# A change to a kernel

A Trainium2 kernel in Tile. Each change is traced through the code before it is run; then its result is given, and at the end why.

## The inputs

From the reference program:

~~~python
D_MODEL = 1024
BATCH = 1
SEQ = 512
DEPTH = 2
GRID_W = 64
CTX_LEN = 256
NA_HEADS = 8
HEAD_DIM = 64
NA_WIDTH = NA_HEADS * HEAD_DIM
WIN_H = 8
WIN_W = 16
SG_GROUPS = 4
SG_CHUNK = 128
SG_WIDTH = 512
D_FF = 2816
ROPE_THETA = 10000.0
EPS = 1e-6
N_MOD = 9
Q0, K0, V0 = 0, NA_WIDTH, 2 * NA_WIDTH
U0 = 3 * NA_WIDTH
VS0 = U0 + SG_WIDTH
G0 = VS0 + SG_WIDTH
IN_COLS = G0 + 2 * D_MODEL
kernel_name = "hybrid_na_gmlp_macaron_dit"
_drawn_inputs = setup_inputs
def setup_inputs(seed: int = 0) -> dict:
    key = jax.random.key(seed)
    ks = jax.random.split(key, 24)
    f32 = jnp.float32
    nrm = lambda k, shape, s: jax.random.normal(k, shape, f32) * s
    D, L = D_MODEL, DEPTH
    return {
        "x": nrm(ks[0], (BATCH, SEQ, D), 1.0),
        "c": nrm(ks[1], (BATCH, D), 1.0),
        "ctx": nrm(ks[2], (BATCH, CTX_LEN, D), 1.0),
        "c_ctx": nrm(ks[3], (D,), 1.0),
        "w_ada": nrm(ks[4], (L, D, N_MOD * D), 0.5 * D ** -0.5),
        "b_ada": nrm(ks[5], (L, N_MOD * D), 0.02),
        "norm_g": 1.0 + nrm(ks[6], (L, 3, D), 0.02),
        "w_ff1_up": nrm(ks[7], (L, D, 2 * D_FF), D ** -0.5),
        "w_ff1_down": nrm(ks[8], (L, D_FF, D), D_FF ** -0.5),
        "w_in": nrm(ks[9], (L, D, IN_COLS), D ** -0.5),
        "b_gate": nrm(ks[10], (L, 2 * D), 0.02),
        "rpb": nrm(ks[11], (L, NA_HEADS, 2 * WIN_H - 1, 2 * WIN_W - 1), 0.1),
        "ln_v_g": 1.0 + nrm(ks[12], (L, SG_WIDTH), 0.02),
        "ln_v_b": nrm(ks[13], (L, SG_WIDTH), 0.02),
        "w_s": nrm(ks[14], (L, SG_GROUPS, SG_CHUNK, SG_CHUNK), 0.5 * SG_CHUNK ** -0.5),
        "b_s": 1.0 + nrm(ks[15], (L, SG_GROUPS, SG_CHUNK), 0.02),
        "w_pa": nrm(ks[16], (L, NA_WIDTH, D), NA_WIDTH ** -0.5),
        "w_pb": nrm(ks[17], (L, SG_WIDTH, D), SG_WIDTH ** -0.5),
        "w_o": nrm(ks[18], (L, D, D), D ** -0.5),
        "w_ff2_up": nrm(ks[19], (L, D, 2 * D_FF), D ** -0.5),
        "w_ff2_down": nrm(ks[20], (L, D_FF, D), D_FF ** -0.5),
        "final_g": 1.0 + nrm(ks[21], (D,), 0.02),
    }
def setup_inputs(seed=0):
    import zlib
    import numpy as np
    out = dict(_drawn_inputs(seed))
    spreads = {}
    factors = {'ctx': 2.846,
     'norm_g': 7.295,
     'b_gate': 8.0,
     'rpb': 34.573,
     'ln_v_g': 31.945,
     'ln_v_b': 29.703,
     'b_s': 8.0,
     'final_g': 7.608}
    for name, (base, spread) in spreads.items():
        noise = np.random.default_rng([zlib.crc32(name.encode()), seed]).standard_normal(out[name].shape)
        drawn = base * np.exp(spread * noise) if base else spread * noise
        out[name] = __import__('jax').numpy.asarray(drawn.astype(out[name].dtype))
    for name, factor in factors.items():
        out[name] = (out[name] * factor).astype(out[name].dtype)
    return out
~~~

## The kernel

This version passes the check below. Parts that the changes do not touch are left out, as marked.

~~~python
import numpy as np
import concourse.bacc as bacc
import concourse.bass as bass
import concourse.tile as tile
from concourse import mybir
from concourse.bass_utils import run_bass_kernel_spmd
F32 = mybir.dt.float32
F32R = mybir.dt.float32r
AF = mybir.ActivationFunctionType
ALU = mybir.AluOpType
P = 128
D = 1024
KD = D // P
DEPTH = 2
NX = 512
NC = 256
T = NX + NC
# ... lines 18 to 20 left out
HD = 64
WIN_W = 16
F = 2816
NF = F // P
EPS = 1e-6
N_MOD = 9
MAINS = ((0, 4), (4, 4), (8, 4), (12, 4), (16, 4))
LAST = (20, 2)
# ... lines 29 to 35 stand in the diff
ROT = 8
EVERY = (2, 3)
LAG_T = 2
LEAD = 3
# ... lines 40 to 53 stand in the diff
HALVES = ((0, 256), (256, 256))
EVEN = ((0, H), (H, H))
LAT = (0, NX)
BOTH = (CTX, LAT)
C_ADA = 0
C_NORM = DEPTH * N_MOD * KD
C_GATE = C_NORM + DEPTH * 3 * KD
# ... lines 61 to 74 left out
def rope_tables():
    lat, _, _ = token_order()
# ... lines 77 to 109 left out
def layout(inp):
# ... lines 111 to 117 left out
    d["condb"] = np.broadcast_to(cond.T.reshape(2, 1, D), (2, P, D))
# ... lines 119 to 128 left out
    for l in range(DEPTH):
        for n in ("1", "2"):
            u = cols_units(a[f"w_ff{n}_up"][l])
            up.append(np.stack([u[:NF], u[NF:]], 1).reshape(2 * NF, P, D))
# ... lines 133 to 153 left out
    d["bt"] = np.concatenate([bias_layout(a["rpb"][l]) for l in range(DEPTH)], 0)
# ... lines 155 to 158 left out
    d["rope"] = rope_tables().reshape(P, 1024)
# ... lines 160 to 164 left out
class Unit:
    __slots__ = ("src", "n", "split", "raw", "hi", "lo")
    def __init__(self, src, n, split=True):
        self.src, self.n, self.split = src, n, split
        self.raw = self.hi = self.lo = None
    def loads(self):
# ... lines 171 to 187 stand in the diff
        self.at = {id(u): i for i, u in enumerate(units)}
        self.first_load, self.last_step = {}, {}
        for i, (u, _) in enumerate(self.load_of):
            self.first_load.setdefault(id(u), i)
        for i, (u, name) in enumerate(self.step_of):
            self.last_step[id(u), name] = i
        self.loaded = self.done = self.used = 0
        self.raw_live = self.w_live = 0
    def tile(self):
        return self.pool.tile([P, 1024], F32R, tag="wq", bufs=self.n_w, name="wq")
    def split(self, src, hi, lo, eng):
        self.nc.scalar.copy(out=hi, in_=src)
# ... lines 200 to 211 stand in the diff
        }[name]()
# ... lines 213 to 224 stand in the diff
            u.raw[0] = None
            self.raw_live -= 1
# ... lines 227 to 244 stand in the diff
        self.done += 1
        return True
    def next_load(self):
        if self.loaded == len(self.load_of) or self.raw_live >= self.room:
            return False
        u, i = self.load_of[self.loaded]
        raw = self.pool.tile([P, 1024], F32, tag="wraw", bufs=self.n_raw, name="wraw")
        if isinstance(u, Pair):
            self.nc.sync.dma_start(out=raw, in_=u.src[i])
            u.raw.append(raw)
        else:
            self.nc.sync.dma_start(out=raw[:, :u.n], in_=u.src[:, :u.n])
            u.raw = raw
        self.raw_live += 1
        self.loaded += 1
        return True
    def advance(self, most=1):
        while True:
            moved = most > 0 and self.next_step()
            most -= moved
            if not (self.next_load() or moved):
                return
    def until(self, u, name):
        at = self.last_step[id(u), name]
        self.advance(max(0, at + 1 - self.done))
        assert self.done > at, "weights not resident"
    def take(self, units):
        for u in units:
            assert u is self.units[self.used], "weights out of order"
            self.used += 1
            if isinstance(u, Unit):
                if u.split:
                    self.until(u, None)
                else:
                    self.advance(0)
                    assert u.raw is not None, "weights not resident"
    def drop(self, units):
# ... lines 282 to 288 stand in the diff
        self.advance(0)
    def drop_quarter(self, u, name):
        u.q[name] = None
        self.w_live -= 1
class Core:
    def __init__(self, nc, tc, pools, A):
        self.nc, self.tc, self.A = nc, tc, A
        self.const, self.wts, self.big, self.tmp, self.psum, self.dram = pools
        self.region_of, self.pool = None, None
        self.tasks = []
        self.side = []
        self.side2 = []
        self.side3 = []
# ... lines 302 to 307 stand in the diff
    def ps(self, name="ps"):
        return self.psum.tile([P, 512], F32, tag="ps", bufs=8, name=name)
    def sm(self, n, name, bufs=4):
        return self.tmp.tile([P, n], F32, tag=name, bufs=bufs, name=name)
# ... lines 312 to 319 stand in the diff
                cm = self.tc.tile_pool(name=name, bufs=1, reuse_waits="tile")
                self.pool = (cm, cm.__enter__())
            self.region_of = name
        return self.pool and self.pool[1]
    def task(self, units, gen, own=False):
        self.tasks.append((units, gen, own))
# ... lines 326 to 331 stand in the diff
                    next(side[0])
                except StopIteration:
                    side.pop(0)
    def drain(self):
        while self.side or self.side2:
            self.step()
    def later(self, make):
        self.side2.append(make())
        return
# ... lines 341 to 347 stand in the diff
            else:
                self.stream.take(us)
            for n in gen() or ():
                for _ in range(1 if n is None else n):
                    self.step()
                self.stream.advance(0 if self.hold else 1)
            self.stream.drop(us)
        self.drain()
        self.region(None)
    def mm3(self, out, groups, w, xs, first, last):
# ... lines 358 to 360 left out
        for g, (o, n) in enumerate(groups):
            nc.tensor.matmul(out[g][:, :n], lhsT=wh, rhs=xh[:, o:o + n], start=first, stop=False)
            nc.tensor.matmul(out[g][:, :n], lhsT=wh, rhs=xl[:, o:o + n], start=False, stop=False)
        for g, (o, n) in enumerate(groups):
            nc.tensor.matmul(out[g][:, :n], lhsT=wl, rhs=xh[:, o:o + n], start=False, stop=last)
    def block(self, out, groups, unit, ks, xs, every=4):
        n = len(ks)
        for i in range(n):
            w = (unit.hi[:, ks[i]:ks[i] + P], unit.lo[:, ks[i]:ks[i] + P])
            self.mm3(out, groups, w, xs[i], i == 0, i == n - 1)
            if (i + 1) % every == 0 and i + 1 < n:
                yield
    def setup(self):
        nc, A, const = self.nc, self.A, self.const
        self.cond = const.tile([P, 16], F32, name="cond")
        nc.scalar.dma_start(out=self.cond, in_=A["cond"].rearrange("p k c -> p (k c)"))
        eye = const.tile([P, P + 2], F32, name="eye")
        nc.scalar.dma_start(out=eye, in_=A["eye"])
        self.eye, self.sel2 = eye[:, :P], eye[:, P:]
        self.cols = const.tile([P, C_ALL], F32, name="cols")
        nc.scalar.dma_start(out=self.cols, in_=A["cols"])
        self.ones = const.tile([P, P], F32, name="ones")
        nc.vector.memset(self.ones, 1.0)
        self.silu_c = const.tile([P, 16], F32, name="silu_c")
# ... lines 385 to 391 left out
        self.scale1 = const.tile([P, KD], F32, name="scale1")
        nc.vector.tensor_scalar(
            out=self.scale1, in0=self.cols[:, C_ADA + KD:C_ADA + 2 * KD], scalar1=1.0, scalar2=None, op0=ALU.add
# ... lines 395 to 400 left out
        self.mods = [const.tile([P, N_MOD, 2, KD], F32, name=f"mods{l}") for l in range(DEPTH)]
        self.xs = self.dram.tile([KD, P, T], F32, name="xs")
        self.half_gate = const.tile([P, DEPTH * 16], F32, name="half_gate")
    def setup_late(self):
        nc = self.nc
        nc.vector.tensor_scalar(
            out=self.half_gate, in0=self.cols[:, C_GATE:C_GATE + DEPTH * 16], scalar1=0.5, scalar2=None, op0=ALU.mult
        )
    def tables(self):
        nc = self.nc
        pool = self.region("A")
        self.bt = [pool.tile([P, 1024], F32, tag=f"bt{i}", name="bt") for i in range(2)]
        self.rope = pool.tile([P, 1024], F32, name="rope")
        nc.sync.dma_start(out=self.rope, in_=self.A["rope"])
# ... lines 415 to 423 stand in the diff
        for c in range(2):
            self.nc.scalar.activation(out=self.condb[c], in_=self.condb[c], func=AF.Silu)
    def ada_units(self, l, idx):
        nc = self.nc
        m = self.mods[l][:, idx]
        conds = (0,) if l == DEPTH - 1 and idx >= 5 else (0, 1)
        def part(d, unit):
            for c in conds:
                if c:
                    yield
                nc.vector.scalar_tensor_tensor(
                    out=self.products, in0=unit.raw, scalar=1.0, in1=self.condb[c], op0=ALU.mult, op1=ALU.mult,
                    accum_out=m[:, c, d:d + 1],
                )
            self.stream.drop([unit])
            if d == KD - 1:
# ... lines 440 to 446 stand in the diff
        def post():
            b = self.cols[:, C_ADA + (l * N_MOD + idx) * KD:][:, :KD]
            for c in conds:
                nc.vector.tensor_tensor(out=m[:, c], in0=m[:, c], in1=b, op=ALU.add)
            if idx % 3 == 1:
                g = self.cols[:, C_NORM + (l * 3 + idx // 3) * KD:][:, :KD]
                for c in conds:
                    nc.vector.scalar_tensor_tensor(
                        out=m[:, c], in0=m[:, c], scalar=1.0, in1=g, op0=ALU.add, op1=ALU.mult
                    )
            if idx % 3 == 2:
                for c in conds:
                    nc.vector.tensor_scalar(out=m[:, c], in0=m[:, c], scalar1=0.5, scalar2=None, op0=ALU.mult)
        units = [Unit(self.A["ada"][(l * N_MOD + idx - 2) * KD + d], 1024, split=False) for d in range(KD)]
        return [((l, idx), ([u], lambda d=d, u=u: start(d, u), True)) for d, u in enumerate(units)]
    def extras(self, n):
        self.owed += n
        while self.owed >= 1:
            self.owed -= 1
            if self.extra:
                self.task(*self.extra.pop(0)[1])
    def require(self, l, idx):
        while self.extra and self.extra[0][0] <= (l, idx):
            self.task(*self.extra.pop(0)[1])
        def rest():
            while self.side3 and (l, idx) not in self.made:
                self.step()
        self.task([], rest)
    def mod(self, l, idx, d, grp):
        assert (l, idx) in self.made, (l, idx)
        return self.mods[l][:, idx, int(grp[0] >= NX), d:d + 1]
    @staticmethod
    def parts(grp):
        o, n = grp
        cut = min(max(NX - o, 0), n)
        return [(a, m, a - o) for a, m in ((o, cut), (o + cut, n - cut)) if m]
    def square(self, box, d, grp, eng=None, merge=True):
# ... lines 484 to 488 left out
        else:
            eng.tensor_tensor(out=sq, in0=x, in1=x, op=ALU.mult)
# ... lines 491 to 493 left out
        else:
            self.nc.gpsimd.tensor_tensor(out=sums[-1], in0=sums[-1], in1=sq, op=ALU.add)
    def rowsum(self, box, grp):
        n = grp[1]
        ps = self.ps("ss")
        tiles = box.pop(("sq", grp))
        for i, sq in enumerate(tiles):
            j = i % 4
            self.nc.tensor.matmul(
                ps[32 * j:32 * j + 32, :n], lhsT=self.ones[:, :32], rhs=sq, start=i < 4, stop=i + 4 >= len(tiles),
# ... lines 504 to 506 left out
    def rstd(self, box, grp, waits=(1, 1, 1), keep=False):
# ... lines 508 to 510 left out
        for _ in range(waits[0]):
# ... lines 512 to 515 left out
        for _ in range(waits[1]):
# ... lines 517 to 529 left out
        for _ in range(waits[2]):
# ... lines 531 to 542 left out
    def norm(self, l, i, box, h, grp, waits=(1, 1, 1), keep=False):
# ... lines 544 to 550 left out
        for d in range(KD + lag):
            if d < KD:
                us[d] = self.t3("nu")[:, :n]
                for p in self.parts(grp):
                    a, m, at = p
                    nc.vector.scalar_tensor_tensor(
                        out=us[d][:, at:at + m], in0=self.x[d][:, a:a + m], scalar=self.mod(l, 3 * i + 1, d, p),
                        in1=r[:, at:at + m], op0=ALU.mult, op1=ALU.mult,
# ... lines 559 to 564 left out
            if d >= lag:
                e = d - lag
                for p in self.parts(grp):
                    a, m, at = p
                    nc.vector.scalar_tensor_tensor(
                        out=hl[e][:, a:a + m], in0=us[e][:, at:at + m], scalar=self.mod(l, 3 * i, e, p),
                        in1=hh[e][:, a:a + m].bitcast(F32), op0=ALU.add, op1=ALU.subtract,
# ... lines 572 to 576 left out
    def combine(self, h):
        nc = self.nc
        hh, hl = h
        pool = self.region("F")
        tile = lambda name: pool.tile([P, T], F32R, tag="tw", bufs=3 * KQ, name=name)
        sub = lambda out, x, y: nc.vector.tensor_tensor(out=out, in0=x, in1=y, op=ALU.subtract)
        t = self.t = {"t42": [], "t3": [], "t1": []}
        lo, hi = slice(0, H), slice(H, T)
        for k in range(KQ):
            b = []
            for d in (k, k + KQ):
                b.append(self.t3("hb"))
                nc.gpsimd.tensor_tensor(out=b[-1], in0=hh[d].bitcast(F32), in1=hl[d].bitcast(F32), op=ALU.add)
            yield
            u, v = b
            sub(u[:, lo], u[:, hi], u[:, lo])
            sub(u[:, hi], v[:, hi], u[:, hi])
            sub(v[:, hi], v[:, hi], u[:, lo])
            sub(v[:, lo], v[:, lo], v[:, hi])
# ... lines 596 to 599 left out
                t["t3"].append((tile("t3h"), tile("t3l")))
            c = slice((k % 2) * H, (k % 2) * H + H)
            self.parted(u[:, hi], *(x[:, c] for x in t["t3"][-1]))
            t["t1"].append(u)
            yield
    def parted(self, src, hi, lo):
        self.nc.scalar.copy(out=hi, in_=src)
        self.nc.vector.tensor_tensor(out=lo, in0=src, in1=hi.bitcast(F32), op=ALU.subtract)
    def settle(self, h):
        while self.side2:
            self.step()
        for k, u in enumerate(self.t["t1"]):
            self.parted(u[:, :H], h[0][k][:, H:], h[1][k][:, H:])
        self.t["t1"] = None
    def operand(self, h, name, k):
        if name == "t3":
            tiles, o = self.t["t3"][k // 2], (k % 2) * H
        elif name in ("t2", "t4"):
            tiles, o = self.t["t42"][k], H * (name == "t2")
        else:
            row, o = {"b11": (k, 0), "t1": (k, H), "b21": (k + KQ, 0), "b22": (k + KQ, H)}[name]
            tiles = h[0][row], h[1][row]
# ... lines 622 to 627 stand in the diff
            wh, wl = w[:, k * P:(k + 1) * P], w[:, 512 + k * P:512 + (k + 1) * P]
            xh, xl = self.operand(h, other, k)
            nc.tensor.matmul(ps[:, :H], lhsT=wh, rhs=xh, start=first and k == 0, stop=False, skip_group_check=True)
            nc.tensor.matmul(ps[:, :H], lhsT=wh, rhs=xl, start=False, stop=False, skip_group_check=True)
            nc.tensor.matmul(
                ps[:, :H], lhsT=wl, rhs=xh, start=False, stop=last and k == KQ - 1, skip_group_check=True
            )
        self.stream.drop_quarter(pair, name)
    def new_h(self):
        return [self.t3("hh", F32R) for _ in range(KD)], [self.t3("hl", F32R) for _ in range(KD)]
    def split(self, name, src, grps):
        nc = self.nc
        hi = self.t3(name + "h", F32R)
        lo = self.t3(name + "l", F32R)
        o, n = grps[0][0], sum(g[1] for g in grps)
        nc.scalar.copy(out=hi[:, o:o + n], in_=src[:, o:o + n])
        nc.vector.tensor_tensor(
            out=lo[:, o:o + n], in0=src[:, o:o + n], in1=hi[:, o:o + n].bitcast(F32), op=ALU.subtract
        )
        return hi, lo
    def residual(self, l, idx, d, grp, ps):
        for p in self.parts(grp):
            o, n, at = p
            self.nc.vector.scalar_tensor_tensor(
                out=self.x[d][:, o:o + n], in0=ps[:, at:at + n], scalar=self.mod(l, idx, d, p), in1=self.x[d][:, o:o + n],
                op0=ALU.mult, op1=ALU.add,
            )
    def close(self, l, idx, units, xs, groups, box, after):
        ks = len(xs)
        def gen():
            left = list(units)
            self.nc.scalar.activation(out=self.sm(16, "nw")[:, :1], in_=self.ones[:, :1], func=AF.Sqrt)
            for gi, grp in enumerate(groups):
                if gi:
                    after(gi - 1)
                for d in range(KD):
                    ps = self.ps()
                    for k in range(ks):
                        i, c = divmod(d * ks + k, KD)
                        u = units[i]
                        if gi == 0 and u in left:
                            left.remove(u)
                            self.stream.take([u])
                        w = (u.hi[:, c * P:(c + 1) * P], u.lo[:, c * P:(c + 1) * P])
                        self.mm3([ps], [grp], w, xs[k](), k == 0, k == ks - 1)
                        if gi == len(groups) - 1 and c == KD - 1:
                            self.stream.drop([u])
                    self.residual(l, idx, d, grp, ps)
                    self.square(box, d, grp)
                    if gi == len(groups) - 1 and d >= HOLD:
                        self.hold = True
                    yield 2
            after(len(groups) - 1)
        self.task(units, gen, own=True)
    def opening(self, blocks, groups, h, done):
        def gen():
            out = [{} for _ in blocks]
            left = list(blocks)
            for gi, grp in enumerate(groups):
                self.drain_to(1 - gi)
                for o in out:
                    o[grp] = o[groups[0]][:, grp[0]:] if gi and groups == HALVES else self.ps()
                pairs = [(bi, k) for bi in range(len(blocks)) for k in range(KD)]
                pairs.sort(key=(lambda p: p[1]) if gi else (lambda p: (p[0] > 1, p[1])))
                for i, (bi, k) in enumerate(pairs):
                    u = blocks[bi]
                    if u in left:
                        left.remove(u)
                        self.stream.take([u])
                    self.mm3([out[bi][grp]], [grp], (u.hi[:, k * P:(k + 1) * P], u.lo[:, k * P:(k + 1) * P]),
# ... lines 698 to 700 left out
            self.stream.drop(blocks)
            done([[o[g] for g in ((groups[0],) if groups == HALVES else sorted(groups))] for o in out])
        self.task(blocks, gen, own=True)
    def drain_to(self, n):
        while len(self.side) > n:
            self.step()
    def ffn(self, l, f, groups, hbox, hgroups, xgroups, box, after, start=False):
        A = self.A
# ... lines 709 to 715 stand in the diff
        def act(j, out, grps):
            nc = self.nc
            s = self.t3("s")
            for gi, (o, n) in enumerate(grps):
                nc.scalar.activation(out=s[:, o:o + n], in_=out[0][gi][:, :n], func=AF.Silu)
                nc.vector.tensor_tensor(out=s[:, o:o + n], in0=s[:, o:o + n], in1=out[1][gi][:, :n], op=ALU.mult)
            g[j] = self.split("g", s, groups)
        def up_pair(j):
            nc = self.nc
            pair = ups[j][0]
            def gen():
                h = hbox["h"]
                if j == j0:
                    self.settle(h)
                self.stream.take([pair])
                x, y, z = self.ps("px"), self.ps("py"), self.ps("pz")
                c, e, s = self.t3("ce"), self.t3("ce"), self.t3("s")
                left, right = slice(0, H), slice(H, T)
                add = lambda out, p, t: nc.vector.tensor_tensor(out=out, in0=p[:, :H], in1=t, op=ALU.add)
                silu = lambda t: nc.scalar.activation(out=t, in_=t, func=AF.Silu)
                copy = lambda out, p: nc.scalar.copy(out=out, in_=p[:, :H])
                self.seven(pair, "a11", "b11", x, True, False, h)
                copy(c[:, left], x)
# ... lines 739 to 748 stand in the diff
                yield
                self.seven(pair, "s3", "t3", x, False, False, h)
                add(e[:, right], x, e[:, left])
# ... lines 752 to 767 stand in the diff
            def gen(u):
                grps = hgroups if seven and not start else groups
                ps = [self.ps() for _ in grps]
                yield from self.block(ps, grps, u, [k * P for k in range(KD)], list(zip(*hbox["h"])), UP_EVERY)
                out.append(ps)
                if len(out) == 2:
                    act(j, out, grps)
# ... lines 775 to 781 stand in the diff
                outs[1].append(out[2])
            self.opening(ups[0] + ups[1][:1], hgroups, lambda: hbox["h"], done)
        def begin():
            nc = self.nc
            blocks = ups[0] + ups[1][:1]
            held = {}
            def load(d):
                held[d] = [self.t3("ch") for _ in range(3)]
# ... lines 790 to 792 left out
            def raw(d):
                ch = held.pop(d)
# ... lines 795 to 805 left out
            def fin(d):
                ps, t = held.pop(d)
# ... lines 808 to 811 left out
                nc.vector.tensor_scalar(
                    out=self.mods[0][:, 0, :, d], in0=ps[:, 256:258], scalar1=self.cols[:, C_ADA + d:C_ADA + d + 1],
                    scalar2=None, op0=ALU.add,
                )
                nc.vector.tensor_scalar(
                    out=self.mods[0][:, 1, :, d], in0=ps[:, 258:260], scalar1=self.scale1[:, d:d + 1],
                    scalar2=self.cols[:, C_NORM + d:C_NORM + d + 1], op0=ALU.add, op1=ALU.mult,
                )
            def gen():
                stream = self.stream
                load(0)
                stream.room = 1
                stream.advance(0)
                load(1)
                stream.room = 2
                stream.advance(0)
                for d in range(KD):
                    for grp in groups:
                        self.square(box, d, grp, nc.vector if grp == CTX else None, False)
                hbox["h"] = self.new_h()
                norms = [self.norm(0, 0, box, hbox["h"], grp, (0, 1, 1), True) for grp in groups]
                step = lambda: [next(n) for n in norms]
                step()
                step()
                stream.advance(1)
                raw(0)
                stream.advance(1)
                step()
                fin(0)
                step()
                step()
                load(2)
                raw(1)
                stream.advance(1)
                stream.take(blocks)
                out = [[self.ps() for _ in groups] for _ in blocks]
                hh, hl = hbox["h"]
                load(3)
                for k in range(KD):
                    for i, (u, ps) in enumerate(zip(blocks, out)):
                        w = (u.hi[:, k * P:(k + 1) * P], u.lo[:, k * P:(k + 1) * P])
                        self.mm3(ps, groups, w, (hh[k], hl[k]), k == 0, k == KD - 1)
                        if i == 0 and k + 1 < KD:
                            fin(k + 1)
                            step()
                            step()
                    if k + 2 < KD:
                        raw(k + 2)
                    if k + 4 < KD:
                        load(k + 4)
                    elif k + 4 == KD:
                        stream.room = stream.n_raw - 1
                    yield 0
                stream.drop(blocks)
                act(0, out[:2], groups)
# ... lines 867 to 869 left out
                self.conditions()
                self.silu_conditions()
                self.side2.append(self.combine(hbox["h"]))
            self.task(blocks, gen, own=True)
        def down(p):
            if p == 0:
                self.require(l, idx)
            f0, m = MAINS[p]
            for d in range(KD):
                u = Unit(A[f"dm{p}"][base * KD + d], m * P)
                def gen(d=d, u=u):
                    ps = [self.ps() for _ in groups]
                    yield from self.block(ps, groups, u, [k * P for k in range(m)], [g[f0 + k] for k in range(m)], DOWN_EVERY)
                    for gi, grp in enumerate(groups):
                        self.residual(l, idx, d, grp, ps[gi])
# ... lines 885 to 902 stand in the diff
        nc = self.nc
        first = {}
        gain = lambda d: self.cols[:, C_FIN + d:C_FIN + d + 1]
        def slot(d, grp):
            i = d % 3
            if i == 0:
# ... lines 909 to 918 left out
        def scaled(d, grp, r):
            o, n = grp
            nc.vector.scalar_tensor_tensor(
                out=slot(d, grp), in0=self.x[d][:, o:o + n], scalar=gain(d), in1=r, op0=ALU.mult, op1=ALU.mult
            )
            out(d, grp)
        def steps(gi):
            grp = o, n = groups[gi]
# ... lines 927 to 935 left out
            for d in range(AT_END):
                scaled(d, groups[0], first["r"])
            yield
            next(gen)
            for d in range(AT_END, KD):
                scaled(d, groups[0], first["r"])
# ... lines 942 to 946 left out
    def mixing(self, l, hbox, hgroups, xgroups, box, after):
        nc, A = self.nc, self.A
        groups = (LAT, CTX)
        qgroups = groups if l == 0 else (LAT,)
# ... lines 951 to 959 left out
        def rope(kind, g, out, grps):
            even, odd = out
            cos, sin = self.rope[:, :NX], self.rope[:, NX:]
            re, ro = self.t3("re"), self.t3("ro")
            cut = ROT * ROWS
            parts = ((0, NX, 0),) if kind == "k" else ((cut, NX - cut, 0), (0, cut, NX - cut))
# ... lines 966 to 969 left out
            for dst, x0, x1, op in ((re, cos, sin, ALU.subtract), (ro, sin, cos, ALU.add)):
# ... lines 971 to 987 left out
        def qk(kind, g):
# ... lines 989 to 998 left out
            if (kind, g) == ("k", 0):
                third = unit(0)
                def done(out):
# ... lines 1002 to 1016 left out
        def values(g):
            us = [unit(8 + 2 * g + s) for s in range(2)]
            def gen():
                v = st["v"][g] = [self.t3("v", F32R) for _ in range(4)]
                for tc in range(T // P):
                    ps = self.ps()
                    by_token(us, lambda t: t[:, tc * P:(tc + 1) * P], ps, 0)
                    for hh, m in ((0, 2), (2, 2)) if tc % 3 == 1 else ((0, 4),):
                        i, o = divmod(4 * tc + hh, 6)
                        to = v[i][:, o * P:(o + m) * P].rearrange("p (a z b) -> p a z b", z=2, b=HD)
                        src = ps[:, hh * HD:(hh + m) * HD].rearrange("p (a b) -> p a b", b=HD)
# ... lines 1028 to 1034 left out
        def restack(head):
# ... lines 1036 to 1042 left out
            bt = self.bt[head % 2]
# ... lines 1044 to 1060 left out
        def scores(item):
            head, lat, i = item["id"]
            qs, ka, kb = item["stack"]
            bt = self.bt[head % 2]
# ... lines 1065 to 1096 left out
        def turn(item):
# ... lines 1098 to 1103 left out
            src = ps[:, :n].rearrange("p (a b) -> p a b", b=P)
            nc.scalar.copy(out=pt[:, :m, 0], in_=src)
            item["pt"], item["ps"] = pt, src
        def remains(item):
            pt, src = item["pt"], item["ps"]
            m = item["n"] // P
            nc.vector.tensor_tensor(out=pt[:, :m, 1], in0=src, in1=pt[:, :m, 0].bitcast(F32), op=ALU.subtract)
        def weighted(item):
# ... lines 1112 to 1132 left out
            if not lat:
                parts = ((0, P, NX + i * P),)
            elif i == 3:
                parts = ((0, cut, NX - cut), (cut, P - cut, 0))
            else:
                parts = ((0, P, i * P + cut),)
# ... lines 1139 to 1190 left out
        def gating_loads():
            self.wsx = self.pool[1].tile([P, 4, 2, P], F32R, tag="wsx", name="wsx")
            self.off = self.pool[1].tile([P, 512], F32, tag="off", name="off")
# ... lines 1194 to 1197 left out
            ps = self.ps("off")
# ... lines 1199 to 1221 left out
        def vs_half(half):
            us = [unit(16 + 2 * half + s) for s in range(2)]
            def gen():
                tiles = st["vs"][half] = [self.t3("vs") for _ in range(wide // 384 + (wide % 384 > 0))]
# ... lines 1226 to 1237 left out
        def gate(n, vh, vl):
            lng = self.cols[:, C_LNG + l * 4:][:, :4]
            for gp in range(2):
# ... lines 1241 to 1253 left out
                for j in range(2):
# ... lines 1255 to 1260 left out
                    nc.gpsimd.tensor_tensor(out=u, in0=u, in1=s, op=ALU.mult)
        def gating():
# ... lines 1263 to 1278 left out
            nc.gpsimd.tensor_tensor(out=self.off, in0=self.off, in1=bs, op=ALU.add)
# ... lines 1280 to 1286 left out
            nc.vector.tensor_scalar(out=var, in0=var, scalar1=EPS, scalar2=None, op0=ALU.add)
# ... lines 1288 to 1290 left out
            nc.vector.tensor_tensor(out=q, in0=r, in1=r, op=ALU.mult)
            nc.vector.tensor_tensor(out=q, in0=q, in1=var, op=ALU.mult)
            nc.vector.tensor_scalar(out=q, in0=q, scalar1=-0.5, scalar2=1.5, op0=ALU.mult, op1=ALU.add)
            nc.vector.tensor_tensor(out=r, in0=r, in1=q, op=ALU.mult)
            yield
            held = None
            for n in range(n_ch + 1):
                pair = None
                if n < n_ch:
                    t = self.t3("vn")
                    for half in range(2):
                        nc.vector.tensor_scalar(
                            out=t[:, 256 * half:256 * half + 256], in0=part(n, half), scalar1=ag[:, n, 0:1],
                            scalar2=r[:, n:n + 1], op0=ALU.subtract, op1=ALU.mult,
                        )
                    pair = self.split("vn", t, ((0, 512),))
# ... lines 1307 to 1310 left out
                held = pair
            st["vs"].clear()
        def gates(d):
            for s, un in enumerate((unit(20 + d), unit(28 + d))):
                def gen(s=s, un=un):
                    ps = [self.ps() for _ in qgroups]
                    yield from self.block(ps, qgroups, un, ks, list(zip(*h())), EVERY[l])
                    if d == KD - 1 and s:
                        self.drain()
                        h()[0].clear()
                        h()[1].clear()
                        st["ab"] = [self.split("oa", st["oa"].pop(i), ((0, wide),)) for i in range(4)]
                    t = self.t3("ga")
                    b = self.half_gate[:, l * 16 + 8 * s + d:][:, :1]
                    for gi, (o, n) in enumerate(qgroups):
                        nc.scalar.activation(out=t[:, o:o + n], in_=ps[gi][:, :n], func=AF.Tanh, bias=b, scale=0.5)
# ... lines 1327 to 1332 stand in the diff
        def merge(d):
            un = Unit(A["pab"][l * KD + d], 1024)
            def gen():
                m = st["g", 0, d]
                for s in range(2):
                    ps = [self.ps() for _ in qgroups]
                    yield from self.block(ps, qgroups, un, ks[4 * s:4 * s + 4], st["ab"][4 * s:4 * s + 4], 2)
                    t = st.pop(("g", s, d))
                    for gi, (o, n) in enumerate(qgroups):
                        nc.vector.scalar_tensor_tensor(
                            out=t[:, o:o + n], in0=t[:, o:o + n], scalar=1.0, in1=ps[gi][:, :n], op0=ALU.add, op1=ALU.mult
                        )
                    if s:
                        nc.vector.tensor_tensor(out=m[:, :wide], in0=m[:, :wide], in1=t[:, :wide], op=ALU.add)
# ... lines 1347 to 1352 stand in the diff
                if d == 0:
                    self.x = [None] * KD
                for e in ([0, 1] if d == 0 else [d + 1] if d + 1 < KD else []):
                    self.x[e] = self.t3("x")
                    nc.gpsimd.dma_start(out=self.x[e][:, :wide], in_=self.xs[e][:, :wide])
                ps = [self.ps() for _ in qgroups]
# ... lines 1359 to 1363 left out
            self.task([un], gen)
        self.task([], lambda: self.tables())
        qk("k", 0)
        qk("q", 0)
        self.task([], lambda: spill())
        self.task([], lambda: gating_loads())
        values(0)
        self.task([], lambda: self.background(attention()))
# ... lines 1372 to 1374 left out
        self.task([], lambda: gating_setup())
# ... lines 1376 to 1378 left out
        vs_half(1)
        self.task([], lambda: self.background(gating()))
        for d in range(KD):
            gates(d)
        self.task([], lambda: join())
        for d in range(KD):
# ... lines 1385 to 1390 stand in the diff
def program(nc, tc, A):
    from contextlib import ExitStack
    with ExitStack() as es:
        pools = [
            es.enter_context(tc.tile_pool(name="const", bufs=1)),
            es.enter_context(tc.tile_pool(name="wts", bufs=1)),
            es.enter_context(tc.tile_pool(name="big", bufs=1)),
            es.enter_context(tc.tile_pool(name="tmp", bufs=1)),
            es.enter_context(tc.tile_pool(name="psum", bufs=8, space=bass.MemoryType.PSUM)),
            es.enter_context(tc.tile_pool(name="dram", bufs=1, space=bass.MemoryType.DRAM)),
        ]
        core = Core(nc, tc, pools, A)
        core.n_t3 = 37
        core.n_raw, core.n_w = 5, 9
        hbox, box = {}, {}
        with tc.manual_schedule():
            core.setup()
            core.extra = [s for l in range(DEPTH) for i in range(2 if l == 0 else 0, N_MOD) for s in core.ada_units(l, i)]
            def then(l, i, groups, sums=False):
                def after(gi):
                    if gi == 0:
                        hbox["h"] = core.new_h()
                    core.background(core.norm(l, i, box, hbox["h"], groups[gi], WAITS[gi]))
                    if gi and sums:
                        core.background(core.later(lambda: core.combine(hbox["h"])))
                return after
            for l in range(DEPTH):
                grps, sgrps = ((LAT, CTX), EVEN) if l == 0 else ((LAT,), HALVES)
                core.ffn(l, 0, (LAT, CTX), hbox, EVEN, BOTH, box, then(l, 1, BOTH), start=l == 0)
                core.mixing(l, hbox, BOTH, sgrps, box, then(l, 2, sgrps, l == 0))
                after = then(1, 0, EVEN, True) if l == 0 else core.finish(HALVES, box)
                core.ffn(l, 1, grps, hbox, sgrps, EVEN if l == 0 else HALVES, box, after)
            core.run()
def launch(d):
    nc = bacc.Bacc("TRN2", target_bir_lowering=False, num_devices=1, dynamic_dma_scratch_size=2048)
    A = {n: nc.dram_tensor(n, a.shape, F32, kind="ExternalInput").ap() for n, a in d.items()}
    A["out"] = nc.dram_tensor("out", (KD, P, NX), F32, kind="ExternalOutput").ap()
# ... lines 1428 to 1430 left out
def kernel(**inputs):
    lat, _, _ = token_order()
# ... lines 1433 to 1436 left out
~~~

## The check

Each version is built for the chip and then run in the instruction-level simulator with its race detector on. The run must end, and the outputs must be finite and agree with the reference within bounds. A version can fail by a data race, a semaphore race, a deadlock, NaN or inf, wrong values, a read of memory that it has not written, or a refusal by the build. The simulator fills memory that was never written with NaN and refuses most reads of bytes that still belong to an earlier tile. Tile gives a tile its slot at its first write; tiles of one tag take their slots in the order in which the code first writes them, while other ready work may be reordered; a deadlock over slots is found when the kernel is built.

## Change 1, to the kernel above

~~~diff
--- before.py
+++ after.py
@@ -29,7 +29,7 @@
 H = T // 2
 KQ = KD // 2
 QUARTERS = ("a11", "a12", "s2", "s1", "s3", "s4", "a22")
-ON_POOL = ("a12", "a22")
+ON_POOL = ("s1", "a22")
 O_LAST = 3
 MASKED = -1e30
 BIG = 3e38
@@ -40,14 +40,15 @@
 FIRST = (2, 1, 2)
 UP_EVERY = 2
 DOWN_EVERY = 2
-EXTRAS = (0.88, 0.7, 0.8, 0)
+EXTRAS = (0.65, 0.65, 0.85, 0)
+MIX_EXTRAS = (1, 0.7)
 QUIET = 5
-START_EXTRAS = 1.05
+START_EXTRAS = 1.2
+STANDARD = (4, 2)
 HOLD = 5
 WAITS_END = (1, 2, 3)
 AT_END = 5
 HOLD_END = 4
-DOWN_SHARE = 0.5
 LAG_W = 4
 WAITS = ((1, 2, 3), (3, 2, 2))
 CTX = (NX, NC)
@@ -171,17 +172,19 @@
         return 1
     def steps(self):
         return (None,) if self.split else ()
+    def tiles(self):
+        return 1 if self.n <= 512 else 2
 class Pair:
-    __slots__ = ("src", "raw", "q", "s3")
+    __slots__ = ("src", "raw", "q", "s3", "begun")
     def __init__(self, src):
-        self.src, self.raw, self.q, self.s3 = src, [], {}, None
+        self.src, self.raw, self.q, self.s3, self.begun = src, [], {}, None, False
     def loads(self):
         return 2
     def steps(self):
         return QUARTERS
 class Stream:
-    def __init__(self, nc, pool, units, n_raw, n_w):
-        self.nc, self.pool, self.units = nc, pool, units
+    def __init__(self, nc, pool, region, units, n_raw, n_w):
+        self.nc, self.pool, self.region, self.units = nc, pool, region, units
         self.n_raw, self.n_w, self.room = n_raw, n_w, n_raw - 1
         self.load_of = [(u, i) for u in units for i in range(u.loads())]
         self.step_of = [(u, name) for u in units for name in u.steps()]
@@ -200,12 +203,10 @@
         eng.tensor_tensor(out=lo, in0=src, in1=hi.bitcast(F32), op=ALU.subtract)
     def quarter(self, u, name):
         nc = self.nc
+        self.begin(u)
         a, b = u.raw
         left = lambda t: t[:, :512]
         right = lambda t: t[:, 512:]
-        add = lambda out, x, y, op: nc.vector.tensor_tensor(out=out, in0=x, in1=y, op=op)
-        if name == "s2":
-            add(left(a), left(b), left(a), ALU.subtract)
         src = {
             "a11": lambda: left(a), "a12": lambda: right(a), "s2": lambda: left(a), "s1": lambda: left(b),
             "s3": lambda: u.s3, "s4": lambda: right(a), "a22": lambda: right(b),
@@ -213,12 +214,9 @@
         w = u.q[name] = self.tile()
         self.split(src, left(w), right(w), nc.gpsimd if name in ON_POOL else nc.vector)
         if name == "a11":
-            u.s3 = self.pool.tile([P, 512], F32, tag="s3", bufs=1, name="s3")
-            add(u.s3, left(a), left(b), ALU.subtract)
-        elif name == "a12":
-            add(left(b), left(b), right(b), ALU.add)
-        elif name == "s1":
-            add(right(a), right(a), left(a), ALU.subtract)
+            self.sum(left(a), left(b), left(a), ALU.subtract)
+        elif name == "s2":
+            self.sum(right(a), right(a), left(a), ALU.subtract)
         elif name == "s3":
             u.s3 = None
         elif name == "s4":
@@ -227,18 +225,32 @@
         elif name == "a22":
             u.raw[1] = None
             self.raw_live -= 1
+            if self.done + 1 < len(self.step_of):
+                n = self.step_of[self.done + 1][0]
+                if isinstance(n, Pair) and len(n.raw) == 2:
+                    self.begin(n)
+    def sum(self, out, x, y, op):
+        self.nc.vector.tensor_tensor(out=out, in0=x, in1=y, op=op)
+    def begin(self, u):
+        if not u.begun:
+            u.begun = True
+            a, b = (t[:, :512] for t in u.raw)
+            u.s3 = self.region("F").tile([P, 512], F32, tag="s3", name="s3")
+            self.sum(u.s3, a, b, ALU.subtract)
+            self.sum(b, b, u.raw[1][:, 512:], ALU.add)
     def next_step(self):
         if self.done == len(self.step_of):
             return False
         u, name = self.step_of[self.done]
-        need = 1 if name else 2
+        need = 1 if name else u.tiles()
         if self.loaded < self.first_load[id(u)] + u.loads() or self.w_live + need > self.n_w:
             return False
         if name:
             self.quarter(u, name)
         else:
-            u.hi, u.lo = self.tile(), self.tile()
-            self.split(u.raw[:, :u.n], u.hi[:, :u.n], u.lo[:, :u.n], self.nc.gpsimd)
+            t = [self.tile() for _ in range(need)]
+            u.hi, u.lo = t[0][:, :u.n], (t[1] if need > 1 else t[0][:, 512:])[:, :u.n]
+            self.split(u.raw[:, :u.n], u.hi, u.lo, self.nc.gpsimd)
             u.raw = None
             self.raw_live -= 1
         self.w_live += need
@@ -282,7 +294,7 @@
         for u in units:
             if u.split:
                 u.hi = u.lo = None
-                self.w_live -= 2
+                self.w_live -= u.tiles()
             else:
                 u.raw = None
                 self.raw_live -= 1
@@ -302,6 +314,7 @@
         self.made = {(0, 0), (0, 1)}
         self.extra = []
         self.owed = 0
+        self.tail = []
         self.hold = False
     def t3(self, name, dt=F32):
         return self.big.tile([P, T], dt, tag="t3", bufs=self.n_t3, name=name)
@@ -312,8 +325,7 @@
     def region(self, name):
         if name != self.region_of:
             if self.pool is not None:
-                assert not self.side3
-                self.condb = self.products = self.bt = self.rope = self.wsx = self.off = None
+                self.bt = self.rope = self.wsx = self.off = None
                 self.pool[0].__exit__(None, None, None)
             self.pool = None
             if name:
@@ -326,6 +338,9 @@
     def background(self, gen):
         self.side.append(gen)
     def step(self):
+        if self.tail:
+            do = self.tail.pop(0)
+            do and do()
         for side in (self.side2, self.side, self.side3):
             if side:
                 try:
@@ -341,7 +356,7 @@
         yield
     def run(self):
         units = [u for us, _, _ in self.tasks for u in us]
-        self.stream = Stream(self.nc, self.wts, units, self.n_raw, self.n_w)
+        self.stream = Stream(self.nc, self.wts, self.region, units, self.n_raw, self.n_w)
         for us, gen, own in self.tasks:
             if own:
                 us = []
@@ -415,9 +430,8 @@
         for bt in self.bt:
             nc.gpsimd.memset(bt[:, 768:], 0.0)
     def conditions(self):
-        pool = self.region("F")
-        self.condb = [pool.tile([P, 1024], F32, tag=f"condb{c}", name="condb") for c in range(2)]
-        self.products = pool.tile([P, 1024], mybir.dt.bfloat16, name="products")
+        self.condb = [self.const.tile([P, 1024], F32, name=f"condb{c}") for c in range(2)]
+        self.products = self.const.tile([P, 1024], mybir.dt.bfloat16, name="products")
         for c in range(2):
             self.nc.sync.dma_start(out=self.condb[c], in_=self.A["condb"][c])
     def silu_conditions(self):
@@ -440,7 +454,6 @@
                 yield
                 post()
                 self.made.add((l, idx))
-            yield
         def start(d, unit):
             self.stream.take([unit])
             self.side3.append(part(d, unit))
@@ -622,6 +635,9 @@
         return tuple(t[:, o:o + H] for t in tiles)
     def seven(self, pair, name, other, ps, first, last, h):
         nc = self.nc
+        while self.stream.loaded < self.stream.first_load[id(pair)] + 2 and self.side3:
+            self.step()
+            self.stream.advance(0)
         self.stream.until(pair, name)
         w = pair.q[name]
         for k in range(KQ):
@@ -709,7 +725,7 @@
         base = l * 2 + f
         idx = 6 * f + 2
         seven = len(groups) > 1
-        j0 = NF if not seven else 3 if start else 2
+        j0 = STANDARD[not start] if seven else NF
         ups = [[Unit(A["up"][(base * NF + j) * 2 + s], 1024) for s in range(2)] if j < j0 else
                [Pair(A["up"][(base * NF + j) * 2:(base * NF + j) * 2 + 2])] for j in range(NF)]
         g = {}
@@ -739,10 +755,10 @@
                 yield
                 self.seven(pair, "a12", "b21", y, True, True, h)
                 add(s[:, left], y, c[:, left])
-                silu(s[:, left])
                 yield
                 self.seven(pair, "s2", "t2", x, False, False, h)
                 copy(c[:, right], x)
+                silu(s[:, left])
                 yield
                 self.seven(pair, "s1", "t1", z, True, False, h)
                 copy(e[:, left], z)
@@ -752,16 +768,17 @@
                 yield
                 self.seven(pair, "s4", "b22", z, False, True, h)
                 add(s[:, right], z, c[:, right])
+                yield
+                self.seven(pair, "a22", "t4", x, False, True, h)
+                nc.vector.tensor_tensor(out=s[:, left], in0=s[:, left], in1=x[:, :H], op=ALU.mult)
                 silu(s[:, right])
-                yield
-                self.seven(pair, "a22", "t4", x, False, True, h)
-                nc.vector.tensor_tensor(out=s[:, right], in0=s[:, right], in1=e[:, right], op=ALU.mult)
-                nc.vector.tensor_tensor(out=s[:, left], in0=s[:, left], in1=x[:, :H], op=ALU.mult)
-                c = e = None
-                g[j] = self.split("g", s, groups)
+                def product():
+                    nc.vector.tensor_tensor(out=s[:, right], in0=s[:, right], in1=e[:, right], op=ALU.mult)
+                def parts():
+                    g[j] = self.split("g", s, groups)
+                self.tail += [None, product, parts]
                 yield
             self.task([pair], gen, own=True)
-            self.extras(2 * (START_EXTRAS if start and j < 6 else EXTRAS[base]))
         outs = [[] for _ in range(NF)]
         def up(j):
             out = outs[j]
@@ -775,7 +792,8 @@
                 yield
             for u in ups[j][1:] if j == 1 else ups[j]:
                 self.task([u], lambda u=u: gen(u))
-                self.extras(START_EXTRAS if start and j < 6 else EXTRAS[base])
+                if start:
+                    self.extras(START_EXTRAS)
         def first():
             def done(out):
                 act(0, out[:2], hgroups if seven else groups)
@@ -885,18 +903,14 @@
                     yield
                 self.task([u], gen)
                 if p < len(MAINS) - 1 or d < QUIET:
-                    self.extras(EXTRAS[base] * DOWN_SHARE)
-        if not start and self.extra:
-            self.task([], lambda: self.conditions())
+                    self.extras(EXTRAS[base])
         j = 0
         for p, (f0, m) in enumerate(MAINS):
             while j <= f0 + m if p < len(MAINS) - 1 else j < NF:
                 (up_pair(j) if j >= j0 else up(j)) if j else begin() if start else first()
-                if j == 0 and not start and self.extra:
-                    self.task([], lambda: self.silu_conditions())
                 j += 1
             down(p)
-        self.require(*((l, 7) if f == 0 else (l + 1, 1)))
+        self.require(*((l, 4) if f == 0 else (l + 1, 1)))
         units = [Unit(A["dl"][base * LAST[1] + k], 1024) for k in range(LAST[1])]
         self.close(l, idx, units, [lambda k=k: g[LAST[0] + k] for k in range(LAST[1])], xgroups, box, after)
     def finish(self, groups, box):
@@ -1327,6 +1341,7 @@
                     st["g", s, d] = t
                     yield
                 self.task([un], gen)
+                self.extras(MIX_EXTRAS[0])
         def join():
             st["ab"] += [self.split("ob", st["u"].pop(i), ((0, wide),)) for i in range(4)]
             st["m"] = {}
@@ -1347,6 +1362,7 @@
                 st["m"][d] = self.split("m", m, ((0, wide),))
                 yield
             self.task([un], gen)
+            self.extras(MIX_EXTRAS[1])
         def project(d):
             un = Unit(A["om"][l * KD + d], (KD - O_LAST) * P)
             def gen():
@@ -1385,6 +1401,7 @@
             merge(d)
         for d in range(KD):
             project(d)
+        self.require(l, 7)
         us = [Unit(A["ol"][l * O_LAST + k], 1024) for k in range(O_LAST)]
         n = KD - O_LAST
         self.close(l, 5, us, [lambda k=k: st["m"][n + k] for k in range(O_LAST)], xgroups, box, after)
~~~

### Trace

**Step 1, the diff in order.**
- Constants: `ON_POOL` becomes ("s1","a22"). `EXTRAS`, `MIX_EXTRAS`, `START_EXTRAS` and `STANDARD` set how many ada units go where and the first seven-product block `j0`.
- `Unit.tiles`: one `wq` tile when n <= 512, with lo at column 512.
- `Pair.begun` and `Stream.begin`: s3 moves from `wts` to region "F", and the sums move earlier.
- `drop` subtracts `u.tiles()`.
- `Core.tail`: product and split of a pair are deferred to later `step()` calls.
- `region`: the side3 assert and the clearing of condb and products go.
- `conditions`: condb and products move to `const`, once.
- `part`: the last `yield` goes.
- `seven`: a loop steps side3 until the pair is loaded.
- `up_pair`: silu calls move, `product`/`parts` are deferred, extras go. `down`: extras without the share. Mixing: extras in gates and merges, `require(l, 7)` before its close.

**Step 2, quarter algebra.** Raw a = [a11|a12], b = [a21|a22]. `begin`: s3 = a11-a21, then left(b) = a21+a22 = s1. After the a11 split, left(a) = s1-a11 = s2. The a12 split reads right(a) untouched. After the s2 split, right(a) = a12-s2 = s4. Then s1, s3, s4 and a22 are split. The old order gave the same values: s2 = left(b)-left(a), s4 = a12-s2. After s4 `u.raw[0]` is None, but `begin` returns on `begun`, and a22 reads b only. Values agree.

**Step 3, early begin.** Inside a22, `self.done` still indexes a22, so `step_of[self.done + 1]` is the next step, and both raws are checked by `len(n.raw) == 2`. Is the single s3 slot free? The s3 split of the old pair was emitted three steps earlier and `u.s3 = None` followed. Free.

**Step 4, can `region("F")` close region A too early?** In mixing, the next pairs come after three `ol` units (6 tiles) and four 1024-wide units (8 tiles). `n_w` is 9 and `ol` is dropped only in the last group of `close`. No pair step can run before that close ends its use of `ol`, and bt, rope, wsx and off have no printed reader there. In layer 1's last ffn there are no pairs. At the start, region is None and F opens. When `tables()` opens A, the last s3 is already read and the next pair is far off.

**Step 5, space.** F before: tw 12 x 3072 = 36864, condb 8192, products 2048, with s3's 2048 in wts: 49152. After: tw 36864 + s3 2048 in F, 10240 in const: 49152. The F-phase total is unchanged. In the A phase const grows by 10240, but the printed A tiles are 8192+4096+4096+2048 = 18432, well below F's 38912; any other A tile is not printed.

**Step 6, the packed unit.** dm units have n = 512: hi = columns 0..511, lo = 512..1023 of one tile, disjoint. `block` reads up to 3*128+128 = 512 in each. om has n = 640, two tiles. `need`, `w_live +=` and `drop` all use `tiles()`, so the count balances.

**Step 7, ada units: does a bulk `require` overrun the raws?** `start` only takes and appends, and `room` is 4, so a long run of takes would trip "weights not resident".
- Start: five units at 1.2 give 5 or 6 (rounding). `require(0,2)` adds 3 or 2. Pair 4's steps have emptied side3, so three raws fit in four.
- Downs: 37 x 0.65 = 24, and with nearly 1 still owed from the start 25, making 33, i.e. idx 2..5 and one unit of idx 6. `require(0,4)` adds none.
- Mixing 0: 16 + 5.6 gives 21, total 54. idx 6 and 7 end at 48, so `require(0,7)` adds none. `require(0,8)` adds two.
- ffn(0,1): 24, so (1,0) and (1,1) are covered. ffn(1,0): about 32, total 56 of 72, past (1,4). Mixing 1 gates take the last 16.

**Step 8, rates.** A two-condition unit takes 2 steps, the eighth takes 3. Eight need 17 steps. At 0.85 per down with 2 steps each, eight arrive per 9.4 downs, 18.8 steps. Gates give 4 or 3 steps per unit, merges 3 per 0.7. The queue stays short, and raw is dropped at the second step. In `seven`, the loop ends when loaded or when side3 is empty; each step advances it.

**Step 9, made flags.** norm 1 needs idx 3,4: `require(l,4)`. The mixing close needs 5 and norm 2 needs 6,7: `require(l,7)` precedes the close, and `rest` steps until made. ffn needs idx 2 or 8, and `down(0)` requires it. The next layer's 0,1 come from `require(l+1,1)`.

**Step 10, conditions.** begin's gen writes condb by DMA and silus it once before the first ada task. It now lives in `const`, so no region close frees it, which answers the removed assert. A second silu would be wrong, and the ffn tasks that called it are gone. `products` is written by VectorE only.

**Step 11, deferred product.** Tail = [None, product, parts]. The pair's last yield pops None. The next pair's yields after a11 and a12 pop product and parts. Is g[j] there for `down`? For j = f0+m-1 the following pair pops it. For j = f0+m (or 20, 21) the first down's two yields, or the steps of `rest` that `require` puts ahead of `down(0)`, pop it, ahead of any reader. Closures bind that generator's own s, e and j. s[right] gets its silu before `product`, and e[right] was written at s3. s[left] has its silu before the multiply by x. x, y and z are not touched by the tail.

**Step 12, t3 slots (37).** Pair 8: x 8, h 16, g[4..6] 6, old s 1, new g[7] 2, new c and s 2 = 35; e is first written at s1. Pair 4: 24+8+3 = 35. The new j0 = 4 keeps combine's four `t1` tiles through up(3): 24+4+g[0..2] 6+s 1+2 = 37. That is exactly full. Does something else hold a t3 there? The start norms and `held` chunks are finished, combine's v tiles are dead after its twelve steps (up(1) and up(2) give twelve). The omitted `keep` lines cannot be judged. Then `settle` frees t1 before pair 4 writes c.

**Step 13, settle at j0.** It overwrites h's right halves after all standard ups 0..3 have been emitted. The write follows their matmuls, and Tile tracks that order. Legal engines: the s1 remainder on GpSimd reads and writes SBUF only, as the Trainium skill's PSUM page demands of that engine.

**Step 14, weighing.** No printed line yields a fault. The riskiest places are the exactly full t3 pool in up(3), closed by the count of 37 against `n_t3 = 37`, and s3 in region F, closed by the `n_w` bound that keeps pairs out of mixing. The forecast is a pass, with the residual risk of a slot deadlock.

Verdict before the run: it passes the check (chance of passing: 80 in 100).

### Result

The version passed the check. It also gave the right result on a Trainium2 chip.

## Why change 1 passed

A near version deadlocked:

~~~text
DeadlockException: Deadlock detected!
Tile gl_1036 (needed by I-1038, InstTensorTensor from kernel.py::660) is waiting for a slot of tag 't3' of pool 'big' (bufs=36); all of that tag's slots are held by gh_1035, gh_641, gh_739, gh_906, gl_642, gl_740, gl_907, hb_670, hb_743, hb_805, hb_860, hh_158, hh_159, hh_160, hh_161, hh_162, hh_163, hh_164, hh_165, hl_166, hl_167, hl_168, hl_169, hl_170, hl_171, hl_172, hl_173, s_1030, x_100, x_102, x_104, x_90, x_92, x_94, x_96, x_98.
[cut]
~~~

From that version to this one:

~~~diff
--- before.py
+++ after.py
@@ -45,5 +45,5 @@
 QUIET = 5
 START_EXTRAS = 1.2
-STANDARD = (5, 2)
+STANDARD = (4, 2)
 HOLD = 5
 WAITS_END = (1, 2, 3)
@@ -1418,6 +1418,6 @@
         ]
         core = Core(nc, tc, pools, A)
-        core.n_t3 = 36
-        core.n_raw, core.n_w = 5, 10
+        core.n_t3 = 37
+        core.n_raw, core.n_w = 5, 9
         hbox, box = {}, {}
         with tc.manual_schedule():
~~~

The change raises the first block done by seven products in the starting `ffn` from 3 to 4 through `STANDARD`. The four `hb` tiles kept in `t["t1"]` are released only by `settle`, when `j == j0`. During `up(3)` the `t3` tiles are 8 `x`, 16 of `hh`/`hl`, 4 `hb`, 6 parts of `g[0..2]`, one `s` and the two new parts: 37, exactly `core.n_t3 = 37`. With the earlier `j0` of 3, `up(2)` peaked at 36.

The near version shows that peak against 36 slots. Its holders are 8 `x`, 8 `hh`, 8 `hl`, 4 `hb`, 4 `gh`, 3 `gl` and `s_1030`: 36. `gl_1036` is the 37th, the low part of `g[3]`. It cannot wait for a release, because `s_1030` is still read by the subtraction that writes it, the `hb` tiles wait for `settle`, and `down(0)` is written later.

`STANDARD = (5, 2)` alone would also fail at 37 slots (not run): `while j <= f0 + m` places `up(4)` before `down(0)`, giving 24+4+8+3 = 39. The deciding rule, that inside `tc.manual_schedule()` a write deadlocks when all slots of its tag are held by tiles that only this write or work behind it in the fixed order releases, fits the message; the demand comes from the code. The build stops there, so nothing reaches a chip. This version itself gave the right result on one.

The trace in hindsight. The forecast was right. Step 12 decided it: "24+4+g[0..2] 6+s 1+2 = 37", which the holder list confirms tile by tile. Two of its details are false, and neither changes a conclusion. Step 3 puts the `s3` split three steps before the early `begin`, but `QUARTERS` ends in `s3`, `s4`, `a22`, so it is two. Step 11 lets the first down pop the tail of pair 20, but pair 21 follows pair 20 before `down(4)`, so its yields pop it. The trace's list of tight places is also short: pair 21 also reaches 37, as 24 for `x` and `h`, 10 for `g[16..20]` and 3 for `c`, `e`, `s`; the passing kernel before the change has that peak too. Step 12 admitted that the omitted `keep` lines could not be judged; in the near version's list no start chunk or norm tile holds a slot, and the pass settles the rest. Step 5 left the unprinted region A tiles open, and step 7 asserted that side3 was empty; the pass closes both for this build.

To carry over. When a change delays the point that frees a set of tiles, recount every live tile of that tag at the last allocation before that point, including the source and both parts of a split, and compare the sum with the tag's slots.
